# A change to a kernel

A Trainium2 kernel in raw Bass. Each change is traced through the code before it is run; then its result is given, and at the end why.

## The inputs

From the reference program:

~~~python
D_MODEL = 1024
BATCH = 1
SEQ = 512
DEPTH = 1
CHUNK = 64
Q_BLOCK = 128
EPS = 1e-6
GLA_HEADS = 4
GLA_DK = D_MODEL // 2 // GLA_HEADS
GLA_DV = D_MODEL // GLA_HEADS
GLA_GATE_RANK = 16
GLA_GATE_TEMP = 16.0
DSA_HEADS = 8
DSA_HEAD_DIM = 128
IDX_HEADS = 8
IDX_DIM = 64
TOPK_MAX = 256
N_GROUPS = 4
EXPERTS_PER_GROUP = 8
N_EXPERTS = N_GROUPS * EXPERTS_PER_GROUP
TOP_K_EXPERTS = 2
EXPERT_HIDDEN = D_MODEL // 2
GLA_QK_W = GLA_HEADS * GLA_DK
GLA_V_W = GLA_HEADS * GLA_DV
DSA_W = DSA_HEADS * DSA_HEAD_DIM
IN_SPLITS = (GLA_QK_W, GLA_QK_W, GLA_V_W, GLA_GATE_RANK, GLA_V_W,
             DSA_W, DSA_W, DSA_W, IDX_HEADS * IDX_DIM, IDX_DIM, IDX_HEADS,
             D_MODEL, D_MODEL)
IN_WIDTH = sum(IN_SPLITS)
kernel_name = "hybrid_gla_dsa_hiermoe_block"
_drawn_inputs = setup_inputs
def setup_inputs(seed: int = 0) -> dict:
    key = jax.random.key(seed)
    ks = jax.random.split(key, 24)
    f32 = jnp.float32
    L, D, F = DEPTH, D_MODEL, EXPERT_HIDDEN
    def nrm(k, shape, scale):
        return jax.random.normal(k, shape, f32) * scale
    return {
        "x": nrm(ks[0], (BATCH, SEQ, D), 1.0),
        "norm1_g": 1.0 + nrm(ks[1], (L, D), 0.05),
        "w_in": nrm(ks[2], (L, D, IN_WIDTH), D ** -0.5),
        "gla_w_a2": nrm(ks[3], (L, GLA_GATE_RANK, GLA_QK_W), GLA_GATE_RANK ** -0.5),
        "gla_b_a": nrm(ks[4], (L, GLA_QK_W), 0.02),
        "gla_norm_g": 1.0 + nrm(ks[5], (L, GLA_DV), 0.05),
        "dsa_q_norm_g": 1.0 + nrm(ks[6], (L, DSA_HEAD_DIM), 0.05),
        "dsa_k_norm_g": 1.0 + nrm(ks[7], (L, DSA_HEAD_DIM), 0.05),
        "idx_k_ln_g": 1.0 + nrm(ks[8], (L, IDX_DIM), 0.05),
        "idx_k_ln_b": nrm(ks[9], (L, IDX_DIM), 0.02),
        "w_branch_gla": nrm(ks[10], (L, GLA_V_W, D), GLA_V_W ** -0.5),
        "w_branch_dsa": nrm(ks[11], (L, DSA_W, D), DSA_W ** -0.5),
        "w_out": nrm(ks[12], (L, D, D), D ** -0.5),
        "norm2_g": 1.0 + nrm(ks[13], (L, D), 0.05),
        "w_router_group": nrm(ks[14], (L, D, N_GROUPS), D ** -0.5),
        "b_router_group": nrm(ks[15], (L, N_GROUPS), 0.01),
        "w_router_expert": nrm(ks[16], (L, D, N_EXPERTS), D ** -0.5),
        "b_router_expert": nrm(ks[17], (L, N_EXPERTS), 0.01),
        "w_exp_gate": nrm(ks[18], (L, N_EXPERTS, D, F), D ** -0.5),
        "w_exp_up": nrm(ks[19], (L, N_EXPERTS, D, F), D ** -0.5),
        "w_exp_down": nrm(ks[20], (L, N_EXPERTS, F, D), F ** -0.5),
    }
def setup_inputs(seed=0):
    import zlib
    import numpy as np
    out = dict(_drawn_inputs(seed))
    spreads = {}
    factors = {'gla_b_a': 5.175,
     'dsa_q_norm_g': 3.841,
     'dsa_k_norm_g': 3.947,
     'idx_k_ln_b': 3.817,
     'b_router_group': 31.508,
     'b_router_expert': 5.509}
    for name, (base, spread) in spreads.items():
        noise = np.random.default_rng([zlib.crc32(name.encode()), seed]).standard_normal(out[name].shape)
        drawn = base * np.exp(spread * noise) if base else spread * noise
        out[name] = __import__('jax').numpy.asarray(drawn.astype(out[name].dtype))
    for name, factor in factors.items():
        out[name] = (out[name] * factor).astype(out[name].dtype)
    return out
~~~

## The kernel

This version passes the check below. Parts that the changes do not touch are left out, as marked.

~~~python
from contextlib import ExitStack
import numpy as np
import concourse.bass as bass
from concourse import mybir
ALU = mybir.AluOpType
ACT = mybir.ActivationFunctionType
F32 = mybir.dt.float32
F32R = mybir.dt.float32r
BF16 = mybir.dt.bfloat16
I32 = mybir.dt.int32
U32 = mybir.dt.uint32
AX = mybir.AxisListType.X
P = 128
# ... lines 14 to 32 left out
def encoder_block(nc, x, norm1_g, w_in, gla_w_a2, gla_b_a, gla_norm_g, dsa_q_norm_g, dsa_k_norm_g,
# ... lines 34 to 36 left out
    _, S, D = x.shape
# ... lines 38 to 50 left out
    T = S // P
    K = D // P
# ... lines 53 to 77 left out
    with ExitStack() as ctx:
# ... lines 79 to 100 left out
        bank = [ctx.enter_context(nc.psum_tensor(f"bank{i}", [P, 512], F32)) for i in range(8)]
# ... lines 102 to 126 left out
        xn = piece(10).rearrange("p (t d) -> p t d", t=T)
# ... lines 128 to 131 left out
        SMALL = ID + 32 + IH
        wsm = m2(0, K * SMALL).rearrange("p (k n) -> p k n", k=K)
        wsm_lo = piece_r(11, K * SMALL).rearrange("p (k n) -> p k n", k=K)
        wsm_hi = piece_r(11, K * SMALL, K * SMALL).rearrange("p (k n) -> p k n", k=K)
# ... lines 136 to 188 left out
        ident = sb("ident", [P, P])
        before = sb("before", [P, P], BF16)
# ... lines 191 to 250 left out
        names = """setup_done g1_loaded wsm_loaded small_loaded ms_ready xn_ready xT_ready hT_hi_ready hT_lo_ready
            wsm_hi_ready wsm_lo_ready whi_ready wlo_ready AT_hi_ready AT_lo_ready BT_hi_ready BT_lo_ready
# ... lines 253 to 289 left out
            i, off = at // 2, at % 2 * PAIR
            return (piece(i, words=PAIR, off=off) if kind == w_raw else piece_r(i, PAIR, off)).rearrange(
                "p (k n) -> p k n", k=K)[:, :, q % 2 * P:(q % 2 + 1) * P]
        def four_quarters(kind, b):
            return piece_r(pair_places(2 * b)[kind == w_hi] // 2).rearrange("p (q k n) -> p q k n", q=2, k=K)
        def freed_by(q):
            return q // 4 * 4 + 4 if q // 4 in TOKEN_BLOCKS else q + 1
        def loaded_at(q):
            if q < Q_P:
                return q % 8, q // 8 + 1
            return 4 + q % 4, Q_P // 8 + (q - Q_P) // 4 + 1
        loads_behind, user = [], {}
        for q in range(Q_END):
            place = (pair_places(q // 2)[0], q % 2)
            loads_behind.append(freed_by(user[place]) if place in user else 0)
            user[place] = q
        split_behind = list(loads_behind)
        split_behind[N_DV:N_DV + 4] = [N_DV - 2, N_DV - 2, N_DV - 1, N_DV - 1]
        split_behind[N_SA:N_SA + 2] = [N_DV + 4, N_DV + 4]
        LATER = tuple(range(1, T))
        ADMITTED = slice(P, S)
        def split_through(n):
            upto = n
            while upto < min(n + 4, Q_END - 1) and split_behind[upto + 1] <= n:
                upto += 1
            return upto
        SETUP_EPS, SETUP_WSM, SETUP_IDENT, SETUP_ALL, SETUP_TOKENS = 1, 2, 3, 4, 5
        KI_MEAN, KI_CEN, KI_SQ, KI_VAR = 1, 2, 3, 4
        TILES = 2 * T
        COMB_BANKS = (2, 3, 6)
        COPIED = {3: 0, TILES - 1: 4}
        ADDED = [j for j in range(TILES) if j not in COPIED]
        def last_added(j):
            return TILES * (PAIRS_E - 1) + ADDED.index(j) + 1
        LOTS = {R: 4, R + 1: 4, R + 2: 2, R + 3: 2, 2 * NE - 4: 2, 2 * NE - 3: 2, 2 * NE - 2: 2, 2 * NE - 1: 2}
        def wgu_loads(u):
            return 16 * sum(LOTS.get(v, 1) for v in range(u % R, u + 1, R))
        def wdn_loads(e):
            return 16 * (e // 3 + 3)
        def combined_in(e):
            p, q = divmod(e, 2)
            if p == 0:
                return [], [], []
            tiles = list(range(TILES * (p - 1), TILES * p))
            if p == PAIRS_E - 1:
                return ([], tiles[6:], []) if q else (tiles[:3], tiles[3:4], tiles[4:6])
            tiles = tiles[T * q:T * q + T]
            first = 2 if q else 0
            return tiles[:first], tiles[first:first + 1], tiles[first + 1:]
# ... lines 339 to 344 stand in the diff
            u = 4 * (n - N_GQ - 1)
            return range(max(u, 0), min(max(u + 4, 0), (T - 1) * IH))
        GATE_PASSES = 3 * 2 * K
        early = [2] + [1] * UNITS + [0]
        late = [1] + [1 if u % 5 in (1, 3) else 0 for u in range(1, UNITS + 2)]
        first_pass = [0]
        for u in range(UNITS + 2):
            first_pass.append(min(first_pass[-1] + early[u] + late[u], GATE_PASSES))
        assert first_pass[-1] == GATE_PASSES
        def gate_tiles(u):
            return [p // 3 for p in range(first_pass[u], first_pass[u + 1]) if p % 3 == 2]
        block = ctx.enter_context(nc.Block())
        @block.sync
        def _(sp):
            def load_quarter(q, src):
                sp.dma_start(quarter(w_raw, q), src).then_inc(w_loaded[loaded_at(q)[0]], 16)
            for t in LATER:
                sp.dma_start(x_sb[:, t, :], xd[:, t, :]).then_inc(x_loaded[t], 16)
            sp.dma_start(x_sb[:, 0, :], xd[:, 0, :]).then_inc(x_loaded[0], 16)
            load_quarter(0, wind[:, :, O_IQ:O_IQ + P])
            with nc.allow_non_contiguous_dma(reason="a few narrow columns, once"):
                sp.dma_start(g1c[:, :], norm1_g[0].rearrange("(k p) -> p k", p=P)).then_inc(s["g1_loaded"], 16)
            load_quarter(1, wind[:, :, O_IQ + P:O_IQ + 2 * P])
            sp.wait_ge(s["setup_done"], SETUP_WSM)
            with nc.allow_non_contiguous_dma(reason="a few narrow columns, once"):
                sp.dma_start(wsm[:, :, 0:ID], wind[:, :, O_IK:O_IK + ID]).then_inc(s["wsm_loaded"], 16)
                sp.dma_start(wsm[:, :, ID:ID + RANK], wind[:, :, O_GA:O_GA + RANK]).then_inc(s["wsm_loaded"], 16)
                sp.dma_start(wsm[:, :, ID + 32:ID + 32 + IH], wind[:, :, O_IW:O_IW + IH]).then_inc(s["wsm_loaded"], 16)
            for q in range(2, 4):
                load_quarter(q, wind[:, :, O_IQ + q * P:O_IQ + (q + 1) * P])
            small = s["small_loaded"]
            with nc.allow_non_contiguous_dma(reason="a few narrow columns, once"):
                sp.dma_start(gqk[:, 0:1], dsa_q_norm_g.rearrange("a p -> p a")).then_inc(small, 16)
                sp.dma_start(gqk[:, 1:2], dsa_k_norm_g.rearrange("a p -> p a")).then_inc(small, 16)
                sp.dma_start(lngb[:, 0:1], idx_k_ln_g.rearrange("a p -> p a")).then_inc(small, 16)
                sp.dma_start(lngb[:, 1:2], idx_k_ln_b.rearrange("a p -> p a")).then_inc(small, 16)
                sp.dma_start(router_b[:, 0:G], b_router_group[0].partition_broadcast(P)).then_inc(small, 16)
                sp.dma_start(router_b[:, G:G + NE], b_router_expert[0].partition_broadcast(P)).then_inc(small, 16)
                sp.dma_start(g2c[:, :], norm2_g[0].rearrange("(k p) -> p k", p=P)).then_inc(small, 16)
                sp.dma_start(g2w[:, :], norm2_g[0].rearrange("(p k) -> p k", k=K)).then_inc(small, 16)
                sp.dma_start(wr[:, :, 0:G], w_router_group[0].rearrange("(k p) n -> p k n", p=P)).then_inc(small, 16)
            block_at = (O_IQ, O_GQ, O_GK, O_GV, O_GV + BLK, O_GR, O_GR + BLK, O_DQ, O_DQ + BLK, O_DK, O_DK + BLK,
                        O_DV, O_DV + BLK, O_SA, O_SA + BLK, O_SB, O_SB + BLK)
            def load_next(q):
                if loads_behind[q]:
                    sp.wait_ge(s["acc_ready"], loads_behind[q])
                if q in (N_DV + 2, N_DV + 3):
                    sp.wait_ge(s["o_ready"], T)
                if q in (N_SA, N_SA + 1):
# ... lines 394 to 428 left out
            def load(u, ks=CHUNKS[0]):
# ... lines 430 to 433 left out
                sp.dma_start(w_place[u % R][:, ks, :], src[u // 2][:, ks, :]).then_inc(wgu_loaded[u % R], 16)
            def load_both(e, ks, u):
                sp.dma_start(w_place[2 * e % R][:, ks, :], wgd[e][:, ks, :]).then_inc(wgu_loaded[u % R], 16)
                sp.dma_start(w_place[(2 * e + 1) % R][:, ks, :], wud[e][:, ks, :]).then_inc(wgu_loaded[u % R], 16)
# ... lines 438 to 508 left out
                        .then_inc(s["m_w"], 16)
            for j in ADDED:
                hf, t = divmod(j, T)
                sp.wait_ge(s["x_added"], last_added(j))
                sp.dma_start(outd[:, t, hf * BLK:(hf + 1) * BLK], x2[:, t, hf * BLK:(hf + 1) * BLK])\
                    .then_inc(s["out_stored"], 16)
            sp.wait_ge(s["out_stored"], 16 * TILES)
        @block.tensor
        def _(pe):
            mm, tr = nc.tensor.matmul, nc.tensor.transpose
            def begin(n):
                if n >= 2:
                    pe.wait_ge(acc_free[n % 2], n // 2)
            def feature_pass(n, i):
                if i == 0:
                    begin(n)
                    pe.wait_ge(s["whi_ready"], n + 1)
                if i == 2:
                    pe.wait_ge(s["wlo_ready"], n + 1)
                w, h = quarter(w_lo if i == 2 else w_hi, n), hT_lo if i == 1 else hT_hi
                cols = ADMITTED if n < N_GQ else slice(0, S)
                for k in range(K):
                    last = mm(bank[n % 2][:, cols], w[:, k, :], h[:, k, cols],
                              start=(i == 0 and k == 0), stop=(i == 2 and k == K - 1))
                if i == 2:
                    last.then_inc(s["acc_ready"], 1)
            def feature_tile(n):
                for i in range(3):
                    feature_pass(n, i)
            def token_tile(n):
                begin(n)
                b, t = divmod(n, 4)
                pe.wait_ge(s["whi_ready"], 4 * b + 4)
                hi, lo = four_quarters(w_hi, b), four_quarters(w_lo, b)
                for h, w in ((hT_hi, hi), (hT_lo, hi), (hT_hi, lo)):
                    if w is lo:
                        pe.wait_ge(s["wlo_ready"], 4 * b + 4)
                    for k in range(K):
                        last = mm(bank[n % 2][:, :], h[:, k, t * P:(t + 1) * P], w[:, :, k, :],
                                  start=(w is hi and h is hT_hi and k == 0), stop=(w is lo and k == K - 1))
                last.then_inc(s["acc_ready"], 1)
            pe.wait_ge(s["setup_done"], SETUP_IDENT)
            for i, t in enumerate(LATER):
                pe.wait_ge(s["xn_ready"], i + 1)
                for k in range(K):
                    last = tr(bank[k][:, t * P:(t + 1) * P], xn[:, t, k * P:(k + 1) * P], ident[:, :])
                    if t == T - 1:
                        last.then_inc(s["xT_ready"], 1)
            pe.wait_ge(s["whi_ready"], 1)
            def first_tile(w, h, k):
                return mm(bank[0][:, ADMITTED], quarter(w, 0)[:, k, :], h[:, k, ADMITTED],
                          start=(w is w_hi and h is hT_hi and k == 0), stop=(w is w_lo and k == K - 1))
            for k in range(K):
                pe.wait_ge(s["hT_hi_ready"], k + 1)
                if k == 0:
                    pe.wait_ge(s["hT_lo_ready"], 1)
                first_tile(w_hi, hT_hi, k)
                if k == K - 2:
                    pe.wait_ge(s["wlo_ready"], 1)
                    for j in range(K - 2):
# ... lines 569 to 581 stand in the diff
            pe.wait_ge(s["hT_lo_ready"], 2 * K)
            for w, h in ((wsm_hi, hT_hi), (wsm_lo, hT_hi), (wsm_hi, hT_lo)):
                for k in range(K):
                    last = mm(bank[6][0:SMALL, :], w[:, k, :], h[:, k, :],
                              start=(w is wsm_hi and h is hT_hi and k == 0), stop=(h is hT_lo and k == K - 1))
            last.then_inc(s["small_ready"], 1)
            for c in range(2, 4):
                feature_tile(N_IQ + c)
                if c == 2:
                    pe.wait_ge(s["ki_evicted"], 1)
                    mm(bank[7][0:ID, :], mean_i[:, :], ki_raw[0:ID, :], start=True, stop=True)\
                        .then_inc(s["ki_norm_step"], 1)
                if c == 3:
                    pe.wait_ge(s["small_evicted"], 1)
                    pe.wait_ge(s["ki_norm_step"], KI_SQ)
                    mm(bank[6][0:ID, :], mean_i[:, :], ki_sq[0:ID, :], start=True, stop=True)\
                        .then_inc(s["ki_norm_step"], 1)
                    pe.wait_ge(s["ki_norm_step"], KI_CEN)
                    for t in range(T):
                        last = tr(bank[7][:, t * IH:(t + 1) * IH], wiT[0:IH, t * P:(t + 1) * P], ident[0:IH, 0:IH])
                    last.then_inc(s["wi_ps"], 1)
            def index_logits(u):
                i, h = u // IH + 1, u % IH
                n, half = (i + 1) * P, slice(h % 2 * ID, h % 2 * ID + ID)
                if u >= 4:
                    pe.wait_ge(s["relu_ready"], u - 3)
                mm(bank[2 + u % 4][:, 0:n], qiT[half, h // 2, i * P:(i + 1) * P], kiT[half, 0:n],
                   start=True, stop=True).then_inc(s["idx_logit_ready"], 1)
            for n in range(N_GQ, N_GV):
                (feature_tile if n < N_GK else token_tile)(n)
                if n == N_GQ + 1:
                    for i in range(2):
                        pe.wait_ge(acc_free[i], (N_IQ + 4) // 2)
                    pe.wait_ge(s["kiT_ready"], 1)
                for u in index_units(n):
                    index_logits(u)
            def gate_product(t):
                mm(bank[2][:, :], gate_in[0:GATE_ROWS, t * P:(t + 1) * P], gate_w[0:GATE_ROWS, :],
                   start=True, stop=True).then_inc(s["a_ready"], 1)
            for n in range(N_GV, N_GR):
                token_tile(n)
                t = n - N_GV - 1
                if t == -1:
                    pe.wait_ge(s["relu_ready"], (T - 1) * IH)
                    pe.wait_ge(s["small_w_ready"], 2)
                    pe.wait_ge(s["small_evicted"], 1)
                    gate_product(0)
                elif t < T:
                    if t + 1 < T:
# ... lines 631 to 676 left out
            def out_transposes(t, hf):
# ... lines 678 to 680 left out
                for k in range(4):
                    last = tr(bank[7][:, k * P:(k + 1) * P], gr[:, t, (4 * hf + k) * P:(4 * hf + k + 1) * P],
                              ident[:, :])
# ... lines 684 to 708 left out
            def prob_transposes(u):
# ... lines 710 to 712 left out
                for j in range(u % T + 1):
                    last = tr(bank[4 + u % 2][:, j * P:(j + 1) * P], prob[u % 3][:, j * P:(j + 1) * P], ident[:, :])
# ... lines 715 to 778 left out
            def x2_transposes(t, hf):
# ... lines 780 to 782 left out
                for k in range(4):
                    last = tr(bank[hf][:, k * P:(k + 1) * P], x2[:, t, (4 * hf + k) * P:(4 * hf + k + 1) * P],
                              ident[:, :])
# ... lines 786 to 814 left out
            def out_pass(n, i, ks):
# ... lines 816 to 822 left out
                for k in ks:
# ... lines 824 to 856 left out
            def first_rows(t, ks=range(K)):
# ... lines 858 to 861 left out
                if t == 0:
                    pe.wait_ge(s["x2_ready"], 2 * T if K - 1 in ks else T + 1)
                for k in ks:
# ... lines 865 to 896 left out
            def gather_transposes(b, done, ks=range(K)):
                for k in ks:
                    last = tr(bank[4 + k // 4 * 3][:, k % 4 * P:(k % 4 + 1) * P],
                              xg[b].rearrange("p (q k) -> p k q", k=K)[:, k, :], ident[:, :])
                if K - 1 in ks:
# ... lines 902 to 912 left out
            def hidden_transposes(done):
                for c in range(2):
                    last = tr(bank[5][:, c * P:(c + 1) * P], hid.rearrange("p (q c) -> p c q", c=2)[:, c, :], ident[:, :])
# ... lines 916 to 936 left out
            def combine_last():
                p = PAIRS_E - 1
                pe.wait_ge(s["x_added"], TILES * p)
                for j, b in COPIED.items():
                    hf, t = divmod(j, T)
                    mm(bank[b][:, :], ident[:, :], x2[:, t, hf * BLK:(hf + 1) * BLK], start=True, stop=False)
# ... lines 943 to 963 left out
            def next_rows(p, ks=range(K)):
                pe.wait_ge(s["he_ready"], 2 * p)
                pe.wait_ge(xg_loaded[p % 2], 16 * ((p + 1) // 2))
                gather_transposes(p % 2, s["xg_T"], ks)
# ... lines 968 to 1000 left out
                with pe.Fori(0, n_more) as t:
                    pe.wait_ge(s["m_xg"], t * 16 + 16)
                    gather_transposes(0, s["xg_T"])
                    pe.wait_ge(s["m_w"], t * 48 + 48)
                    pe.wait_ge(s["he_ready"], t + (NE + 1))
                    gate_up(bank[0], both_of(0)[0], 0, s["gu_ready"])
                    pe.wait_ge(s["hid_ready"], t + (NE + 1))
                    hidden_transposes(s["hidT_ps"])
                    pe.wait_ge(s["hidT_ready"], t + (NE + 1))
                    down(bank[1], [wdn[0][:, h] for h in range(2)], 0, s["y_ready"])
                    pe.wait_ge(s["y_lo_ready"], t * 2 + (2 * NE + 2))
                    pe.wait_ge(s["m_pick"], t * 2 + 2)
                    for j in range(TILES):
                        hf, i = divmod(j, T)
                        if j >= 3:
                            pe.wait_ge(s["m_added"], t * TILES + (j - 2))
                        combine_tile(bank[COMB_BANKS[j % 3]][:, :], m_pick[hf], y_hi[0][hf], y_lo[0][hf], i, s["m_comb"])
                    pe.wait_ge(s["m_added"], t * TILES + TILES)
            combine_last()
        @block.scalar
        def _(act):
            A = nc.scalar.activation
            act.wait_ge(s["setup_done"], SETUP_EPS)
            A(orr[:, 0:1], eps[:, 0:1], ACT.Sqrt)
            def square_rows(i, t):
                act.wait_ge(x_loaded[t], 16)
                A(xn[:, t, :], x_sb[:, t, :], ACT.Square, scale=float(D) ** -0.5,
                  accum_out=ms[:, t:t + 1]).then_inc(s["ms_ready"], 1)
            def root_rows(i, t):
                act.wait_ge(s["ms_ready"], i + 1)
                A(ms[:, t:t + 1], ms[:, t:t + 1], ACT.Sqrt, bias=eps[:, 0:1]).then_inc(s["rs_ready"], 1)
            for i, t in enumerate((*LATER, 0)):
                square_rows(i, t)
                root_rows(i, t)
            done = [1]
            def split_hi(upto):
                while done[0] <= min(upto, Q_END - 1):
                    q = done[0]
                    act.wait_ge(w_loaded[loaded_at(q)[0]], 16 * loaded_at(q)[1])
                    if q == N_DV:
                        act.wait_ge(s["kv_ready"], 2 * T)
                    A(quarter(w_hi, q), quarter(w_raw, q), ACT.Copy).then_inc(s["whi_ready"], 1)
                    done[0] += 1
            def before_tile(n):
                split_hi(split_through(n))
            act.wait_ge(s["g1_loaded"], 16)
            for k in range(K):
                act.wait_ge(s["xT_ready"], k + 1)
                A(hT_hi[:, k, ADMITTED], bank[k][:, ADMITTED], ACT.Copy, scale=g1c[:, k:k + 1])\
# ... lines 1050 to 1063 stand in the diff
                n = N_IQ + c
                before_tile(n)
                act.wait_ge(s["acc_ready"], n + 1)
                A(qiT[:, c, ADMITTED], bank[n % 2][:, ADMITTED], ACT.Copy).then_inc(acc_free[n % 2], 1)
                if c == 2:
                    act.wait_ge(s["ki_norm_step"], KI_CEN)
                    A(ki_sq[0:ID, :], ki_cen[0:ID, :], ACT.Square).then_inc(s["ki_norm_step"], 1)
                if c == 3:
                    act.wait_ge(s["ki_norm_step"], KI_VAR)
                    A(ki_raw[0:ID, :], bank[6][0:ID, :], ACT.Sqrt, bias=eps[0:ID, 0:1]).then_inc(s["ki_std_ready"], 1)
            def evict_tokens(n, first, dst, func=ACT.Copy):
                half, t = divmod(n - first, T)
                act.wait_ge(s["acc_ready"], n + 1)
                A(dst[:, t, half * BLK:(half + 1) * BLK], bank[n % 2][:, :], func).then_inc(acc_free[n % 2], 1)
            for n in range(N_GQ, N_GV):
                before_tile(n)
                if n < N_GK:
                    act.wait_ge(s["acc_ready"], n + 1)
                    A(gqT[:, n - N_GQ, :], bank[n % 2][:, :], ACT.Copy, scale=float(DK) ** -0.5)\
                        .then_inc(acc_free[n % 2], 1)
                else:
                    evict_tokens(n, N_GK, gk)
                for u in index_units(n):
                    w = (u // IH + 2) * P
                    act.wait_ge(s["idx_logit_ready"], u + 1)
                    if u >= 2:
                        act.wait_ge(s["relu_used"], u - 1)
                    A(relu[u % 2][:, 0:w], bank[2 + u % 4][:, 0:w], ACT.Relu).then_inc(s["relu_ready"], 1)
            def gate_log(t):
                act.wait_ge(s["a_abs"], t + 1)
                A(g_log, g_abs, ACT.Exp).then_inc(s["act_s"], 1)
                act.wait_ge(s["act_s"], t + 1)
                A(g_abs, g_log, ACT.Ln, bias=one[:, 0:1]).then_inc(s["a_exp"], 1)
            for n in range(N_GV, N_GR):
                before_tile(n)
                evict_tokens(n, N_GV, gv)
                t = n - N_GV - 1
                if t == -1:
                    gate_log(0)
                elif t < T:
                    act.wait_ge(s["suf_ready"], t + 1)
                    A(g_kd, bank[3][:, :], ACT.Exp).then_inc(s["kd_ready"], 1)
                    act.wait_ge(s["ind_ready"], t + 1)
                    A(decay[:, :, 2 * t:2 * t + 2], bank[4][:, 0:2 * GH].rearrange("p (h c) -> p h c", h=GH),
                      ACT.Exp).then_inc(s["decay_ready"], 1)
                    if t + 1 < T:
                        gate_log(t + 1)
            for n in range(N_GR, N_Q):
                before_tile(n)
# ... lines 1113 to 1118 left out
            def evict_out(t, hf):
                act.wait_ge(s["oT_ready"], 2 * t + hf + 1)
                A(AT[:, 4 * hf:4 * hf + 4, t * P:(t + 1) * P],
                  bank[7][:, :].rearrange("p (k t) -> p k t", k=4), ACT.Copy).then_inc(s["AT_ready"], 1)
            for j in range(2 * H):
# ... lines 1124 to 1130 left out
                A(sq_hi[j % 2], sq[j % 2], ACT.Copy).then_inc(s["qk_sq_ready"], 1)
# ... lines 1132 to 1158 left out
            def hi_of(dst, src, k, done_):
                A(dst[:, k], src[:, k], ACT.Copy).then_inc(s[done_], 1)
            act.wait_ge(s["AT_ready"], 2 * T)
            for u in range(UNITS + 2):
# ... lines 1163 to 1167 left out
                if u >= 2:
# ... lines 1169 to 1173 left out
                    A(probT[v % 3][:, 0:n], bank[4 + v % 2][:, 0:n], ACT.Copy).then_inc(s["pT_evicted"], 1)
                    if v % T == 0 and v >= T:
                        act.wait_ge(s["av_done"], v)
                        h = v // T - 1
                        A(BT[:, h, :], bank[6 + h % 2][:, :], ACT.Copy).then_inc(s["BT_ready"], 1)
# ... lines 1179 to 1186 left out
            A(BT[:, H - 1, :], bank[6 + (H - 1) % 2][:, :], ACT.Copy).then_inc(s["BT_ready"], 1)
# ... lines 1188 to 1214 left out
            def evict_x2T(t, hf):
                act.wait_ge(s["x2T_ps"], T * hf + t + 1)
                A(x2T[:, 4 * hf:4 * hf + 4, t * P:(t + 1) * P],
                  bank[hf][:, :].rearrange("p (k t) -> p k t", k=4), ACT.Copy).then_inc(s["x2T_ready"], 1)
# ... lines 1219 to 1234 left out
            def high_parts(onto, b, q, done):
                for hf in range(2):
                    half = (hf + q) % 2
                    rows = slice(half * WIDE, (half + 1) * WIDE)
                    A(y_hi[b][hf][rows, :], onto[rows, :], ACT.Copy).then_inc(done, 1)
# ... lines 1240 to 1243 left out
            for e in range(NE):
# ... lines 1245 to 1248 left out
                A(hidT, bank[5][:, 0:HALF].rearrange("p (c h s) -> p c h s", c=2, h=2), ACT.Copy)\
                    .then_inc(s["hidT_ready"], 1)
                if e in (0, NE - 2):
                    silu(e + 1)
                act.wait_ge(s["y_ready"], e + 1)
                if p >= 2:
                    act.wait_ge(s["comb_ps"], TILES * (p - 1))
                high_parts(y_bank(e), p % 2, q, s["y_hi_ready"])
            n_more = act.value_load(own_i[0:1, MORE:MORE + 1], min_val=0, max_val=MORE)
            with act.If(n_more > 0):
                act.wait_ge(s["comb_ps"], TILES * (PAIRS_E - 1))
                with act.Fori(0, n_more) as t:
                    act.wait_ge(s["m_xg"], t * 16 + 16)
                    A(m_scratch[0:WIDE, :], xg[0][0:WIDE, :], ACT.Square, scale=float(D) ** -0.5,
                      accum_out=m_ms[0:WIDE, :]).then_inc(s["m_sq"], 1)
                    act.wait_ge(s["m_sq"], t + 1)
                    A(m_ms[0:WIDE, :], m_ms[0:WIDE, :], ACT.Sqrt, bias=eps[0:WIDE, 0:1]).then_inc(s["m_root"], 1)
                    act.wait_ge(s["gu_ready"], t + (NE + 1))
                    act.wait_ge(s["m_rs"], t * 3 + 3)
                    A(silu_g, gate_half(0), ACT.Silu, scale=m_sc[:, 0:1]).then_inc(s["silu_ready"], 1)
                    act.wait_ge(s["hidT_ps"], t + (NE + 1))
                    A(hidT, bank[5][:, 0:HALF].rearrange("p (c h s) -> p c h s", c=2, h=2), ACT.Copy)\
                        .then_inc(s["hidT_ready"], 1)
                    act.wait_ge(s["y_ready"], t + (NE + 1))
                    high_parts(bank[1], 0, 0, s["y_hi_ready"])
            for i, (j, b) in enumerate(COPIED.items()):
                hf, t = divmod(j, T)
                act.wait_ge(s["comb_ps"], TILES * (PAIRS_E - 1) + j + 1)
                A(x2[:, t, hf * BLK:(hf + 1) * BLK], bank[b][:, :], ACT.Copy).then_inc(s["act_s"], 1)
                act.wait_ge(s["act_s"], 2 * T + i + 1)
                act.dma_start(outd[:, t, hf * BLK:(hf + 1) * BLK], x2[:, t, hf * BLK:(hf + 1) * BLK])\
                    .then_inc(s["out_stored"], 16)
            act.wait_ge(s["out_stored"], 16 * TILES)
        @block.vector
        def _(dve):
            V = nc.vector
            st = Steps(dve, s["dve_s"])
            st.did(V.memset(gate_in[0:GATE_LO, :].bitcast(F32), 1.0))
            st.did(V.memset(gate_in[GATE_LO:GATE_HI_AGAIN, :].bitcast(F32), 0.0))
            st.did(V.memset(gate_in[GATE_HI_AGAIN:GATE_ROWS, :].bitcast(F32), 1.0))
            def norm_rows(i, t):
                dve.wait_ge(s["rs_ready"], i + 1)
                st.did(V.reciprocal(rs[:, t:t + 1], ms[:, t:t + 1]))
                st.settle()
                V.tensor_scalar(xn[:, t, :], x_sb[:, t, :], rs[:, t:t + 1], None, ALU.mult).then_inc(s["xn_ready"], 1)
            def lo_of_rows(n, k, cols, picture):
                dve.wait_ge(s["hT_hi_ready"], n + k + 1)
                V.scalar_tensor_tensor(hT_lo[:, k, cols], picture, g1c[:, k:k + 1],
                                       hT_hi[:, k, cols].bitcast(F32), ALU.mult, ALU.subtract)\
# ... lines 1298 to 1307 stand in the diff
            V.tensor_tensor(wsm_lo, wsm, wsm_hi.bitcast(F32), ALU.subtract).then_inc(s["wsm_lo_ready"], 1)
            dve.wait_ge(s["small_ready"], 1)
            V.tensor_copy(ki_raw[0:ID, :], bank[6][0:ID, :]).then_inc(s["ki_evicted"], 1)
            V.tensor_copy(gate_in[GATE_HI:GATE_HI + RANK, :], bank[6][ID:ID + RANK, :])
            st.did(V.tensor_copy(gate_in[GATE_HI_AGAIN:GATE_HI_AGAIN + RANK, :], bank[6][ID:ID + RANK, :]))
            st.settle()
            V.tensor_tensor(gate_in[GATE_LO:GATE_LO + RANK, :], bank[6][ID:ID + RANK, :],
                            gate_in[GATE_HI_AGAIN:GATE_HI_AGAIN + RANK, :].bitcast(F32), ALU.subtract)
            V.tensor_scalar(wiT[0:IH, :], bank[6][ID + 32:ID + 32 + IH, :], float(ID) ** -0.5 * float(IH) ** -0.5,
                            None, ALU.mult).then_inc(s["small_evicted"], 1)
            dve.wait_ge(s["ki_evicted"], 1)
            dve.wait_ge(s["ki_norm_step"], KI_MEAN)
            V.tensor_tensor(ki_cen[0:ID, :], ki_raw[0:ID, :], bank[7][0:ID, :], ALU.subtract)\
                .then_inc(s["ki_norm_step"], 1)
            dve.wait_ge(s["ki_std_ready"], 1)
            st.did(V.reciprocal(ki_raw[0:ID, :], ki_raw[0:ID, :]))
            st.settle()
            dve.wait_ge(s["ki_norm_step"], KI_CEN)
            st.did(V.scalar_tensor_tensor(kiT[0:ID, :], ki_cen[0:ID, :], lngb[:, 0:1], ki_raw[0:ID, :],
                                          ALU.mult, ALU.mult))
            st.settle()
            st.did(V.tensor_scalar(kiT[0:ID, :], kiT[0:ID, :], lngb[:, 1:2], None, ALU.add))
            st.settle()
            V.tensor_copy(kiT[ID:2 * ID, :], kiT[0:ID, :]).then_inc(s["kiT_ready"], 1)
            dve.wait_ge(s["wi_ps"], 1)
            V.tensor_copy(wi[:, :, :], bank[7][:, 0:T * IH].rearrange("p (t h) -> p t h", t=T))\
                .then_inc(s["wi_ready"], 1)
            dve.wait_ge(s["wi_ready"], 1)
            u = 0
            for i in range(1, T):
                n = (i + 1) * P
                for h in range(IH):
                    dve.wait_ge(s["relu_ready"], u + 1)
                    if h == 0:
                        V.tensor_scalar(bias[i][:, :], relu[u % 2][:, 0:n], wi[:, i, 0:1], None, ALU.mult)\
                            .then_inc(s["relu_used"], 1)
                    else:
                        dve.wait_ge(s["relu_used"], u)
                        V.scalar_tensor_tensor(bias[i][:, :], relu[u % 2][:, 0:n], wi[:, i, h:h + 1],
                                               bias[i][:, :], ALU.mult, ALU.add).then_inc(s["relu_used"], 1)
                    u += 1
                dve.wait_ge(s["relu_used"], u)
                st.did(V.memset(bias[i][0:CHUNK, n - CHUNK:n], NEG))
            st.settle()
            ROUNDS = TOPK // 8
            rounds = [0]
            def topk_round():
                if rounds[0] < ROUNDS:
                    rounds[0] += 1
# ... lines 1357 to 1731 left out
                    V.scalar_tensor_tensor(hid, up_half(0), m_sc[:, 1:2], silu_g,
                                           ALU.mult, ALU.mult).then_inc(s["hid_ready"], 1)
                    for hf in range(2):
                        dve.wait_ge(s["y_hi_ready"], t * 2 + (2 * NE + hf + 1))
                        low_part(bank[1], 0, 0, hf, s["y_lo_ready"])
                    for j in range(TILES):
                        dve.wait_ge(s["m_comb"], t * TILES + (j + 1))
                        add_tile(j, bank[COMB_BANKS[j % 3]][:, :]).then_inc(s["m_added"], 1)
                    dve.wait_ge(s["m_added"], t * TILES + TILES)
            for j in ADDED:
                dve.wait_ge(s["comb_ps"], TILES * (PAIRS_E - 1) + j + 1)
                dve.wait_ge(s["x_added"], TILES * (PAIRS_E - 1))
                add_tile(j, bank[COMB_BANKS[ADDED.index(j) % 3]][:, :]).then_inc(s["x_added"], 1)
        @block.gpsimd
        def _(pool):
            Q = nc.gpsimd
            st = Steps(pool, s["pool_s"])
            def step(instruction):
                st.did(instruction)
                st.settle()
            Q.memset(eps[:, :], EPS).then_inc(s["setup_done"], 1)
            Q.memset(wsm[:, :, :], 0.0).then_inc(s["setup_done"], 1)
            pool.wait_ge(s["setup_done"], SETUP_WSM)
            def ones_where(tile, value, *selects):
                step(Q.memset(tile, value))
                for base, cm, pattern in selects:
                    step(Q.affine_select(out=tile, in_=tile, compare_op=ALU.is_ge, fill=0.0, base=base,
                                           pattern=pattern, channel_multiplier=cm))
            ones_where(ident[:, :], 1.0, (0, 1, [[-1, P]]), (0, -1, [[1, P]]))
            pool.engine_nop().then_inc(s["setup_done"], 1)
            ones_where(mean_m[:, :].bitcast(F32), 1.0 / HD)
            ones_where(mean_i[:, :], 1.0 / ID)
            ones_where(one[:, :], 1.0)
            ones_where(ones_b[:, :], 1.0)
            ones_where(before[:, :], 1.0, (-1, -1, [[1, P]]))
            inv = 1.0 / GATE_TEMP
            ones_where(suffix[:, :], inv, (-1, 1, [[-1, P]]))
            step(Q.memset(suffix[CHUNK:P, 0:CHUNK], 0.0))
            ones_where(chunk_of[:, 0:1], inv, (CHUNK - 1, -1, [[0, 1]]))
            ones_where(chunk_of[:, 1:2], inv, (-CHUNK, 1, [[0, 1]]))
            step(Q.memset(no_token[:, :, 0], S))
            step(Q.memset(no_token[:, :, 1], 0))
            step(Q.memset(row_more[:, 0:1], S))
            step(Q.memset(row_more[:, 1:2], 0))
            step(Q.memset(bias0[:, :], 0.0))
            Q.memset(bias0[0:CHUNK, CHUNK:P], NEG).then_inc(s["bias_ready"], 1)
            def split_lo(first, end):
                for q in range(first, end):
                    pool.wait_ge(s["whi_ready"], q + 1)
# ... lines 1781 to 1786 stand in the diff
                step(Q.iota(entry[:, k, :, 0], pattern=[[P, T]], base=0, channel_multiplier=1))
            step(Q.iota(tok_less[:, :], pattern=[[P, T]], base=-S, channel_multiplier=1,
                          allow_small_or_imprecise_dtypes=True))
            step(Q.memset(slot_no[:, SLOTS:WIDE], -1.0))
            step(Q.iota(slot_no[:, 0:SLOTS], pattern=[[1, SLOTS]], base=0, channel_multiplier=0,
                          allow_small_or_imprecise_dtypes=True))
            step(Q.iota(eio[:, :], pattern=[[1, NE]], base=0, channel_multiplier=0,
                          allow_small_or_imprecise_dtypes=True))
            step(Q.iota(gio[:, :].rearrange("p (g e) -> p g e", g=G), pattern=[[1, G], [0, EPG]], base=0,
                          channel_multiplier=0, allow_small_or_imprecise_dtypes=True))
# ... lines 1797 to 1808 stand in the diff
                .then_inc(s["small_w_ready"], 1)
            pool.wait_ge(s["xn_ready"], T)
            pool.dma_start(wa2[0:RANK, :], gla_w_a2[0]).then_inc(s["gla_loaded"], 16)
            pool.dma_start(wa2[RANK:RANK + 1, :], gla_b_a).then_inc(s["gla_loaded"], 16)
            pool.dma_start(gnorm[:, :], gla_norm_g[0].partition_broadcast(P)).then_inc(s["gla_loaded"], 16)
            lo_end = split_through(N_Q - 1) + 1
            split_lo(3, N_GK)
            step(Q.memset(gate_w[0:GATE_ROWS, :].bitcast(F32), 0.0))
            pool.wait_ge(s["gla_loaded"], 48)
            st.did(Q.tensor_copy(gate_w[GATE_HI:GATE_HI + RANK + 1, :], wa2[0:RANK + 1, :]))
            st.settle()
            st.did(Q.tensor_copy(gate_w[GATE_LO:GATE_LO + RANK + 1, :], wa2[0:RANK + 1, :]))
            st.settle()
            Q.tensor_tensor(gate_w[GATE_HI_AGAIN:GATE_HI_AGAIN + RANK + 1, :], wa2[0:RANK + 1, :],
                            gate_w[GATE_HI:GATE_HI + RANK + 1, :].bitcast(F32), ALU.subtract)\
                .then_inc(s["small_w_ready"], 1)
            pool.wait_ge(s["small_w_ready"], 2)
            split_lo(N_GK, lo_end)
            for j in range(2 * H):
                split_lo(lo_end, split_through(N_Q + j) + 1)
                lo_end = split_through(N_Q + j) + 1
                pool.wait_ge(s["qk_sq_ready"], 2 * j + 2)
                Q.tensor_tensor(sq_lo[j % 2], sq[j % 2], sq_hi[j % 2].bitcast(F32), ALU.subtract)\
                    .then_inc(s["qk_sq_lo_ready"], 1)
            split_lo(lo_end, N_SA + 2)
            pool.wait_ge(s["o_normed"], T)
            Q.iota(tok_iota, pattern=[[1, S]], base=0, channel_multiplier=0,
                   allow_small_or_imprecise_dtypes=True).then_inc(s["setup_done"], 1)
            def head_lo(which, k):
                src, lo, hi = (AT, AT_lo, AT_hi) if which == "AT" else (BT, BT_lo, BT_hi)
                pool.wait_ge(s[which + "_hi_ready"], k + 1)
                Q.tensor_tensor(lo[:, k, :], src[:, k, :], hi[:, k, :].bitcast(F32), ALU.subtract)\
                    .then_inc(s[which + "_lo_ready"], 1)
            split = N_SA + 2
            for u in range(UNITS + 2):
                for n in gate_tiles(u):
                    split_lo(split, N_SA + n + 4)
                    split = N_SA + n + 4
                if u >= T and u % T == 0:
                    head_lo("AT", u // T - 1)
                if u > T and u % T == 2 and u // T - 1 < H - 1:
                    head_lo("BT", u // T - 1)
            head_lo("BT", H - 1)
            split_lo(split, Q_P + 4)
            split_lo(Q_P + 4, Q_END)
            pool.wait_ge(wout_lo_ready[0], K)
            for k in range(K):
                pool.wait_ge(s["wout_hi_ready"], K + k + 1)
                Q.tensor_tensor(wout_lo[1][:, k, :], wout_sb[1][:, k, :], wout_hi[1][:, k, :].bitcast(F32),
# ... lines 1858 to 1926 left out
~~~

## The check

Each version is built for the chip and then run in the instruction-level simulator with its race detector on. The run must end, and the outputs must be finite and agree with the reference within bounds. A version can fail by a data race, a semaphore race, a deadlock, NaN or inf, wrong values, a read of memory that it has not written, or a refusal by the build. The simulator fills memory that was never written with NaN and refuses most reads of bytes that still belong to an earlier tile.

## Change 1, to the kernel above

~~~diff
--- before.py
+++ after.py
@@ -339,6 +339,7 @@
         assert NE % 3 == 2 and NE % 2 == 0
         UNITS = H * T
         SMALL_DMAS = 9
+        FIRST_ROWS_AT = 3
         def first_rows_T(k):
             return bank[2 + k % 6][:, k // 6 * P:(k // 6 + 1) * P]
         def index_units(n):
@@ -569,13 +570,14 @@
                         first_tile(w_lo, hT_hi, j)
                 pe.wait_ge(s["hT_lo_ready"], k + 1)
                 first_tile(w_hi, hT_lo, k)
+                if k == FIRST_ROWS_AT:
+                    pe.wait_ge(s["xn_ready"], T)
+                    for j in range(K):
+                        last = tr(first_rows_T(j), xn[:, 0, j * P:(j + 1) * P], ident[:, :])
+                    last.then_inc(s["xT_ready"], 1)
             for k in range(K - 2, K):
                 last = first_tile(w_lo, hT_hi, k)
             last.then_inc(s["acc_ready"], 1)
-            pe.wait_ge(s["xn_ready"], T)
-            for k in range(K):
-                last = tr(first_rows_T(k), xn[:, 0, k * P:(k + 1) * P], ident[:, :])
-            last.then_inc(s["xT_ready"], 1)
             feature_tile(N_IQ + 1)
             pe.wait_ge(s["setup_done"], SETUP_ALL)
             pe.wait_ge(s["wsm_lo_ready"], 1)
@@ -1050,14 +1052,14 @@
                     .then_inc(s["hT_hi_ready"], 1)
             act.wait_ge(s["whi_ready"], 1)
             split_hi(1)
-            act.wait_ge(s["wsm_loaded"], 48)
-            A(wsm_hi, wsm, ACT.Copy).then_inc(s["wsm_hi_ready"], 1)
             act.wait_ge(s["xT_ready"], K + 1)
             for k in range(K):
                 if k >= 6:
                     act.wait_ge(s["hT_lo_ready"], K + k - 5)
                 A(hT_hi[:, k, 0:P], first_rows_T(k), ACT.Copy, scale=g1c[:, k:k + 1])\
                     .then_inc(s["hT_hi_ready"], 1)
+            act.wait_ge(s["wsm_loaded"], 48)
+            A(wsm_hi, wsm, ACT.Copy).then_inc(s["wsm_hi_ready"], 1)
             act.wait_ge(s["setup_done"], SETUP_ALL)
             split_hi(2)
             for c in range(4):
@@ -1298,10 +1300,10 @@
                     .then_inc(s["hT_lo_ready"], 1)
             for i, t in enumerate(LATER):
                 norm_rows(i, t)
+            norm_rows(T - 1, 0)
             dve.wait_ge(s["g1_loaded"], 16)
             for k in range(K):
                 lo_of_rows(0, k, ADMITTED, bank[k][:, ADMITTED])
-            norm_rows(T - 1, 0)
             for k in range(K):
                 lo_of_rows(K, k, slice(0, P), first_rows_T(k))
             dve.wait_ge(s["wsm_hi_ready"], 1)
@@ -1781,6 +1783,7 @@
                     Q.tensor_tensor(quarter(w_lo, q), quarter(w_raw, q), quarter(w_hi, q).bitcast(F32),
                                     ALU.subtract).then_inc(s["wlo_ready"], 1)
             pool.wait_ge(w_loaded[0], 16)
+            pool.wait_ge(s["xn_ready"], T)
             Q.tensor_copy(quarter(w_hi, 0), quarter(w_raw, 0)).then_inc(s["whi_ready"], 1)
             split_lo(0, 1)
             for k in range(TOP_E):
@@ -1797,12 +1800,13 @@
             step(Q.iota(tio[:, :], pattern=[[1, MORE]], base=0, channel_multiplier=0,
                           allow_small_or_imprecise_dtypes=True))
             pool.engine_nop().then_inc(s["setup_done"], 1)
+            split_lo(1, 2)
             tab = row_token.rearrange("(p n) a -> p (n a)", p=SLOTS)
             pool.dma_start(tab, no_token[0:SLOTS].rearrange("p n a -> p (n a)")).then_inc(s["table_zero"], 16)
             with nc.allow_non_contiguous_dma(reason="the routers' columns"):
                 pool.dma_start(wr[:, :, G:G + NE], w_router_expert[0].rearrange("(k p) n -> p k n", p=P))\
                     .then_inc(s["wr_loaded"], 16)
-            split_lo(1, 3)
+            split_lo(2, 3)
             pool.wait_ge(s["wr_loaded"], 16)
             pool.wait_ge(s["small_loaded"], 16 * SMALL_DMAS)
             Q.tensor_tensor(wr[:, :, :], wr[:, :, :], g2c[:, :].unsqueeze(2).to_broadcast([P, K, G + NE]), ALU.mult)\
~~~

### Trace

1. The diff by hunk.
   - A constant, `FIRST_ROWS_AT = 3`.
   - PE: the eight transposes of token tile 0 (banks 2 to 7, `xT_ready`) move from after the first feature tile into its k loop, at k == 3.
   - ACT: the `wsm_hi` copy moves behind the eight `hT_hi[:, k, 0:P]` evictions.
   - DVE: `norm_rows(T - 1, 0)` moves ahead of the eight `lo_of_rows(0, ...)`.
   - Pool: a new wait `xn_ready >= T` before the copy of quarter 0.
   - Pool: `split_lo(1, 3)` becomes `split_lo(1, 2)`, placed before the table DMAs, and `split_lo(2, 3)` after them.

2. Constants: S = 512, P = 128, so T = 4 and K = 8. `LATER` is 1, 2, 3; `ADMITTED` is columns 128:512. `first_rows_T(j)` gives bank 2, 3, 4, 5, 6, 7 at columns 0:128 for j = 0..5, then banks 2 and 3 at columns 128:256 for j = 6, 7. The transposes of `LATER` put feature group k in `bank[k]`, columns 128:512, for k = 0..7.

3. Deadlock through the new early wait on `xn_ready`? PE at k = 3 waits for 4. DVE gives 1, 2, 3 from `LATER`, and the fourth from `norm_rows(3, 0)`, which needs `rs_ready >= 4`. ACT supplies that in its opening loop, which runs through `(*LATER, 0)` before any wait on PE. DVE now runs this row before `lo_of_rows`, so PE's wait does not depend on later DVE work. In the old DVE order the fourth row came after all eight lo parts; these do not need PE's loop either. This wait closes.

4. Pool: is `xn_ready >= T` reachable before `whi_ready` 1? `rs_ready` needs `eps` and the x loads. `eps` is set at Pool's start, and `setup_done` reaches SETUP_IDENT before this place. Nothing in DVE's `norm_rows` needs `whi_ready`. PE waits for `whi_ready >= 1` after its `LATER` transposes, and ACT after its first eight evictions. No cycle. `split_lo(1, 2)` waits for `whi_ready >= 2`, which ACT's `split_hi(1)` gives right after `whi_ready >= 1` and the quarter load. The nop that reaches SETUP_ALL stands before it. `wlo_ready` still counts quarters 0, 1, 2 in order.

5. ACT: `wsm_hi` later. DVE waits for `wsm_hi_ready` only after all sixteen lo parts, and PE reads the small weights after `wsm_lo_ready`. ACT's evictions at k = 6 and 7 wait for `hT_lo_ready` 9 and 10, which DVE gives without needing `wsm_hi`. No cycle. The copy keeps its `wsm_loaded >= 48`.

6. `xT_ready`: PE raises it to 8 in the t = 3 transposes and to 9 at the new place, both on one in-order engine. ACT waits for 1..8, then 9. The value 9 still comes only from the last transpose, so the semaphore itself holds.

7. What did the old place of the transposes rest on? The loop had passed `pe.wait_ge(s["hT_lo_ready"], k + 1)` at k = 7, so `hT_lo_ready >= 8`. DVE increments it after reading `bank[k][:, ADMITTED]`, and that read waits for `hT_hi_ready >= k + 1`, ACT's read of the same bank. Thus 8 meant both readers had finished with banks 0 to 7.

8. What holds at the new place? The trips of the loop:
   - k = 0: `hT_hi_ready >= 1`, `hT_lo_ready >= 1`.
   - k = 3: `hT_hi_ready >= 4`, `hT_lo_ready >= 4`.
   
   Then comes `xn_ready >= 4`, already given before DVE's first lo part. So banks 0, 1, 2 and 3 are finished by both readers, and nothing is known of 4 to 7.

9. Are bytes overwritten? j = 6 and 7 write banks 2 and 3 at 128:256, the old data of groups 2 and 3, whose lo parts are done at a count of 4. j = 2..5 write banks 4..7 at 0:128, apart from the unread 128:512. No live byte is lost; this is why 3 looks like a sufficient choice.

10. Is the bank itself guarded? j = 2 writes `bank[4][:, 0:128]` on all partitions. At `hT_lo_ready` = 4 DVE moves to `lo_of_rows(0, 4, ...)`, reading `bank[4][:, 128:512]`. ACT may be reading bank 4 to 7 with `A(hT_hi[:, k, ADMITTED], bank[k][:, ADMITTED], ...)`; it waits only for `xT_ready`, already 8. The Trainium skill's PSUM page states that a TensorE write and a VectorE or ScalarE read on the same bank and 32-partition quadrant collide even at disjoint columns, and must be guarded by bank.

11. Could another wait order them? Between the k = 3 wait and the transpose to bank 4 stand only `xn_ready` and the transposes to banks 2 and 3. The next `hT_lo_ready` wait, for 5, comes at k = 4, after all eight transposes. DVE's read at k = 4 waits for `hT_hi_ready >= 5`, which does not involve PE's transposes. Nothing in either direction orders PE's write to bank 4 with DVE's read of it; the same holds for banks 5, 6 and 7.

12. Does the timing bring them together? PE is released by the lo part of k = 3, and DVE starts k = 4, a PSUM read of 384 columns, at the same moment. PE reaches bank 4 after two 128-column transposes, and banks 5 to 7 soon after, while DVE still has four groups to read. An overlap is likely, if not on bank 4 then on a later one.

13. A second consequence: `xT_ready` = 9 can come while DVE is still on groups 4 to 7. ACT has finished its own admitted evictions by program order, then reads `first_rows_T(2)` in bank 4 while DVE may still read bank 4's admitted columns. ACT's guards exist only for k >= 6, so ACT against DVE on banks 4 to 7 is unordered as well.

14. Other users: the first tile's sums in bank 0 are untouched by transposes to banks 2 to 7. `feature_tile(N_IQ + 1)` uses bank 1, after the loop's final count of 8. Both are sound.

15. Weighing: the waits of steps 3 to 6 are satisfiable and no live byte is overwritten. The fault is PE's writes to banks 4 to 7 beside unfinished DVE (and possibly ACT) reads of those banks, with no ordering on any schedule. The forecast is a race report of the PSUM bank kind.

Verdict before the run: it fails with a data race (chance of passing: 7 in 100).

### Result

The version failed with a data race.

~~~text
PsumBankConflict: PSUM bank conflict (core 0): PE WRITE(bank4) and the earlier Activation READ(bank4) both use PSUM bank 4, partitions 0-31, and nothing orders them: the earlier instruction is Activation instruction #14 and engine PE is only synchronized with Activation instructions through #13.
Prior Instruction I-5711 : ACT Activation wait:S[xT_ready]>=5 out=[dt.float32r@piece0_r_53_set+2176:[[4096, 128], [1, 384]]] in=[dt.float32@bank4_set+128:[[512, 128], [1, 384]], 0, dt.float32@g1c_set+4:[[8, 128], [1, 1]], 0] func=ActivationFunctionType.Copy  update:S[hT_hi_ready]++1
Current Instruction I-550 :  PE Matmult out=[dt.float32@bank4_set:[[512, 128], [1, 128]]] in=[dt.float32@ident_set:[[128, 128], [1, 128]], dt.float32@arena_set+41216:[[45056, 128], [1, 128]]] start_tensor_calc=True stop_tensor_calc=True is_transpose=True tile_size=(128, 128) tile_position=(0, 0) 
~~~

## Trying a fix

Steps 10 and 11 found this: the PE WRITE is the `j == 2` transpose into `bank4`, the Activation READ (instruction #14, `xT_ready` >= 5) is ACT's `k == 4` eviction. Packing all eight transposes into banks 2 and 3 also answers step 13, given denser ACT guards.

~~~diff
--- before.py
+++ after.py
@@ -342,5 +342,5 @@
         FIRST_ROWS_AT = 3
         def first_rows_T(k):
-            return bank[2 + k % 6][:, k // 6 * P:(k // 6 + 1) * P]
+            return bank[2 + k % 2][:, k // 2 * P:(k // 2 + 1) * P]
         def index_units(n):
             u = 4 * (n - N_GQ - 1)
@@ -1055,6 +1055,6 @@
             act.wait_ge(s["xT_ready"], K + 1)
             for k in range(K):
-                if k >= 6:
-                    act.wait_ge(s["hT_lo_ready"], K + k - 5)
+                if k >= 2:
+                    act.wait_ge(s["hT_lo_ready"], K + k - 1)
                 A(hT_hi[:, k, 0:P], first_rows_T(k), ACT.Copy, scale=g1c[:, k:k + 1])\
                     .then_inc(s["hT_hi_ready"], 1)
~~~

Count 4 frees banks 2 and 3, whose 1024 columns hold eight 128-column tiles. ACT's `k` shares a bank with DVE's `k - 2`, finished at `hT_lo_ready` = `K + k - 1`; DVE's own wait covers the reverse. ACT at `k == 2` needs 9, which DVE reaches after ACT's `k == 0` eviction, so no cycle forms. Bank 6 still waits for `2 * K`. The remaining risk is a fault in left-out lines; a pass is likely. Chance of passing: 90 in 100.

The patched version passed the check.

The pass confirms that packing the transposes into banks 2 and 3 with the denser ACT guards closes both pairs; the patched version was not run on a chip. No run tested either hunk alone. The patch cures the fault and keeps the transposes at k == 3. It shortens the lead that ACT may have over DVE: from `k == 2` each first-row eviction waits for DVE's part of `k - 2`, where before only `k == 6` and `k == 7` waited, for the part of `k - 6`. With the old bank layout, `FIRST_ROWS_AT = K - 1` would put the transposes behind the wait for 8 and so restore the order too, but it gives up the place at k == 3; it was not run.

## Why change 1 failed

The rule that decides the case comes from the Trainium skill's PSUM page: two engines on one bank and quadrant need an order, whatever the columns. Before the change the loop's last wait, `hT_lo_ready` at 8, stood ahead of all eight transposes and gave that order.

A chip is exposed too: the skill gives a `PSUM_COLLISION` error and wrong data for a colliding read. An overlap with DVE's reads is likely, since DVE still has banks 4 to 7 to read when its count of 4 releases PE; how ACT's reads fall in time is not known, and neither was run on a chip.

The trace in hindsight. The forecast was right. Steps 8 and 10 decided it. One detail is false: step 11 says that only `xn_ready` and two transposes stand between the k = 3 wait and the transpose to bank 4, and step 12 counts only those transposes, but `first_tile(w_hi, hT_lo, k)` stands there too. It is a matmul into bank 0 and waits for nothing, so the ordering argument is unchanged. Steps 11 and 12 followed only the DVE reader; the message names ACT, which step 10 had included. The failing run does not show step 13's second fault, ACT's first-row reads against DVE's unfinished reads of banks 4 to 7. The patched version lacks it, because its first rows lie in banks 2 and 3, which DVE has left by the count of 4. Step 12's timing is an estimate, and step 14's bank 1 rests on the value of `N_IQ`, which is left out.

To carry over. When an engine's accesses to PSUM are moved between counted waits, list the bank and the quadrants of each and compare them with what the other engines' counts have released at that trip; disjoint columns of one bank and quadrant do not count as free.
